# A change to a kernel

A Trainium2 kernel in Tile. Each change is traced through the code before it is run; then its result is given, and at the end why.

## The inputs

From the reference program:

~~~python
D_MODEL = 2048
BATCH = 1
SEQ = 256
DEPTH = 1
GRID_W = 64
GM_GROUPS = 8
GM_HEAD = 128
GM_WIDTH = GM_GROUPS * GM_HEAD
CHUNK = 128
NA_HEADS = 16
NA_HEAD_DIM = 64
NA_WIDTH = NA_HEADS * NA_HEAD_DIM
NA_KR = 8
NA_KC = 16
N_BRANCH = 2
IN_COLS = 2 * GM_WIDTH + 3 * NA_WIDTH + N_BRANCH * D_MODEL
D_FF = 5504
CONV_W = 3
RMS_EPS = 1e-6
LN_EPS = 1e-5
NEG_INF = -1e30
kernel_name = "hybrid_gmlp_natten_convffn_encoder"
_drawn_inputs = setup_inputs
def setup_inputs(seed: int = 0) -> dict:
    key = jax.random.key(seed)
    ks = jax.random.split(key, 17)
    f32 = jnp.float32
    n = lambda k, s: jax.random.normal(k, s, f32)
    return {
        "x": n(ks[0], (BATCH, SEQ, D_MODEL)),
        "norm_mix": 1.0 + 0.1 * n(ks[1], (DEPTH, D_MODEL)),
        "w_in": n(ks[2], (DEPTH, D_MODEL, IN_COLS)) * D_MODEL ** -0.5,
        "gm_ln_g": 1.0 + 0.1 * n(ks[3], (DEPTH, GM_WIDTH)),
        "gm_ln_b": 0.01 * n(ks[4], (DEPTH, GM_WIDTH)),
        "gm_w_s": n(ks[5], (DEPTH, GM_GROUPS, CHUNK, CHUNK)) * CHUNK ** -0.5,
        "gm_b_s": 1.0 + 0.1 * n(ks[6], (DEPTH, GM_GROUPS, CHUNK)),
        "na_rpb": 0.5 * n(ks[7], (DEPTH, NA_HEADS, 2 * NA_KR - 1, 2 * NA_KC - 1)),
        "w_branch": n(ks[8], (DEPTH, GM_WIDTH + NA_WIDTH, D_MODEL)) * GM_WIDTH ** -0.5,
        "w_out": n(ks[9], (DEPTH, D_MODEL, D_MODEL)) * D_MODEL ** -0.5,
        "norm_ffn": 1.0 + 0.1 * n(ks[10], (DEPTH, D_MODEL)),
        "w_up": n(ks[11], (DEPTH, D_MODEL, 2 * D_FF)) * D_MODEL ** -0.5,
        "conv_k": n(ks[12], (DEPTH, CONV_W, 2 * D_FF)) * CONV_W ** -0.5,
        "conv_b": 0.01 * n(ks[13], (DEPTH, 2 * D_FF)),
        "w_down": n(ks[14], (DEPTH, D_FF, D_MODEL)) * D_FF ** -0.5,
        "norm_final": 1.0 + 0.1 * n(ks[15], (D_MODEL,)),
    }
def setup_inputs(seed=0):
    import zlib
    import numpy as np
    out = dict(_drawn_inputs(seed))
    spreads = {}
    factors = {'gm_ln_b': 8.0, 'conv_b': 8.0}
    for name, (base, spread) in spreads.items():
        noise = np.random.default_rng([zlib.crc32(name.encode()), seed]).standard_normal(out[name].shape)
        drawn = base * np.exp(spread * noise) if base else spread * noise
        out[name] = __import__('jax').numpy.asarray(drawn.astype(out[name].dtype))
    for name, factor in factors.items():
        out[name] = (out[name] * factor).astype(out[name].dtype)
    return out
~~~

## The kernel

This version passes the check below. Parts that the changes do not touch are left out, as marked.

~~~python
from contextlib import ExitStack
import concourse.bass as bass
import concourse.tile as tile
from concourse import mybir
from concourse._compat import with_exitstack
from concourse.masks import make_identity
F32 = mybir.dt.float32
F32R = mybir.dt.float32r
AF = mybir.ActivationFunctionType
OP = mybir.AluOpType
AX = mybir.AxisListType
PSUM = bass.MemoryType.PSUM
T = 256
D = 2048
NT = T // 128
KD = D // 128
# ... lines 17 to 20 left out
DFF = 5504
NF = DFF // 128
# ... lines 23 to 26 left out
ROWS = T // 64
NBLK = 4
WIN = 32
WIN0 = (0, 8, 24, 32)
UNION = 40
HPG = 4
RUN = (ROWS - 1) * RPB_C + WIN
RMS_EPS = 1e-6
# ... lines 35 to 41 stand in the diff
LINE = 64
LOW_AT = 56
# ... lines 44 to 49 stand in the diff
TURN_X2 = ((3, 5), (2, 4))
def weight_stream():
    groups, order = {}, []
    def add(key, kind, w, pieces):
        groups[key] = (kind, w, pieces)
        order.extend([key] * len(pieces))
    def by_two(row0, nk, *blocks):
        return [([row0 + k for k in range(k0, min(k0 + 2, nk))], blocks) for k0 in range(0, nk, 2)]
    def nat(key, w, row0, nk, c0):
        add(key, "nat", w, by_two(row0, nk, (c0, 512)))
    def qk(j):
        add(("qk", j), "ws", "w_in", by_two(0, KD, (Q0 + j * 256, 256), (K0 + j * 256, 256)))
    def wide(key, w, c0, tiles):
        add(key, "wide", w, [([k], ((c0, 1024),)) for k in tiles])
    def gate(br, j):
        nat(("gate", br, j), "w_in", 0, KD, (GA0, GB0)[br] + j * 512)
    def branch(br, j):
        nat(("branch", br, j), "w_branch", br * 8, 8, j * 512)
    add(("vg",), "wide", "w_in", [([k], (("x", T), (V0, 1024))) for k in range(KD)])
    for j in range(2):
        add(("u", j), "ws", "w_in", by_two(0, KD, (U0 + j * 512, 512)))
    for j in range(2):
        nat(("va", j), "w_in", 0, KD, VA0 + j * 512)
# ... lines 73 to 81 left out
        branch(1, j)
    for br in range(2):
        wide(("gates", br), "w_in", (GA0, GB0)[br] + 1024, range(KD))
    for j in (2, 3):
        branch(0, j)
        branch(1, j)
    for j in range(2):
        wide(("out", j), "w_out", j * 1024, range(KD))
    for n, (f0, f1) in enumerate(FF_BLOCKS):
        for f in range(f0, f1, 2):
            nb = min(2, f1 - f) * 128
            add(("up", f), "ws", "w_up", by_two(0, KD, (f * 128, nb), (DFF + f * 128, nb)))
        for j in range(2):
            wide(("down", n, j), "w_down", j * 1024, down_tiles(n))
    return groups, order
def down_tiles(n):
    f0, f1 = FF_BLOCKS[n]
    return list(range(f0, f1))
def weight_pieces():
    groups, order = weight_stream()
    out, count, at = [], {}, 0
    for key in order:
        _, w, pieces = groups[key]
        tiles, blocks = pieces[count.get(key, 0)]
        count[key] = count.get(key, 0) + 1
        cols = sum(n for _, n in blocks)
        out.append((key, w, tiles, blocks, at, cols))
        at += 128 * len(tiles) * cols
    return out, at
def packed_weights(arrays):
    import numpy as np
    pieces, total = weight_pieces()
    flat = np.empty(total, np.float32)
    for _, w, tiles, blocks, at, cols in pieces:
        d = flat[at:at + 128 * len(tiles) * cols].reshape(128, len(tiles), cols)
        for k, t in enumerate(tiles):
            c = 0
            for c0, cn in blocks:
                rows = slice(t * 128, (t + 1) * 128)
                d[:, k, c:c + cn] = arrays["x"][0, :, rows].T if c0 == "x" else arrays[w][0, rows, c0:c0 + cn]
# ... lines 122 to 124 left out
def trunk_kernel(ctx, tc, x, weights, vectors, ln_g, ln_b, w_s_turned, b_s, rpb, norm_final, out):
    nc = tc.nc
    ctx.enter_context(tc.manual_schedule())
    def pool(name, side="left", bufs=1, space=None):
        kw = {} if space is None else {"space": space}
        st = ExitStack()
        p = st.enter_context(tc.tile_pool(name=name, bufs=bufs, side=side, reuse_waits="tile", **kw))
        return p, st
    def keep(name, side="left", bufs=1, space=None):
        p, st = pool(name, side, bufs, space)
        ctx.push(st)
        return p
    psum = keep("psum", space=PSUM)
    const = keep("const")
    wpool = keep("weights")
# ... lines 140 to 145 stand in the diff
    spare = list(range(8))
    def bank():
        n = spare.pop(0)
        banks[n] = psum.tile([128, 512], F32, name=f"bank{n}")
        return banks[n]
    def free(*ps):
        for p in ps:
            n = [m for m, b in banks.items() if b is p][0]
            banks[n] = None
            spare.append(n)
    pieces, _ = weight_pieces()
    kinds = {key: g[0] for key, g in weight_stream()[0].items()}
    size_of = {key: len(g[2]) for key, g in weight_stream()[0].items()}
    starts = {}
    for i, p in enumerate(pieces):
        starts.setdefault(p[0], i)
    raw_free = [(wpool, f"wraw{n}") for n in range(RAW)]
    start_free = []
    unit_free = [(wpool, n) for n in range(UNITS[0])]
# ... lines 165 to 170 stand in the diff
    cur = [0]
    def at(i, f):
        tasks.setdefault(i, []).append(f)
    def run_tasks(i):
# ... lines 175 to 187 stand in the diff
            slot = slots.pop(0)
            w = slot[0].tile([128, size if i < KD else BLOCK], F32, name=slot[1])
# ... lines 190 to 198 stand in the diff
        l = slot[0].tile([128, BLOCK + LINE], F32R, name=f"wlo{slot[1]}")[:, low_at:low_at + BLOCK]
        units[key] = (h, l, slot)
        return h, l
# ... lines 202 to 209 stand in the diff
        half_free.extend((p, n) for n in range(HALVES))
    def fewer_units():
        gone.append(fx["p"])
        for free_list in (unit_free, half_free):
            free_list[:] = [slot for slot in free_list if slot[0] is not fx["p"]]
    def high(h, w):
        nc.scalar.activation(h, w, AF.Copy)
    def low(l, w, h):
        nc.vector.tensor_sub(l, w, h.bitcast(F32))
    def split_first(i):
        def go():
            h, l = unit(i)
            w = raw[i][0]
            x, g, dst = w[:, :T], gmix[:, i:i + 1], xT[i]
            if i == 0:
                nc.vector.tensor_scalar(dst[:, 0, :], x, g, None, op0=OP.mult)
            else:
                nc.scalar.activation(dst[:, 0, :], x, AF.Copy, scale=g)
            nc.vector.scalar_tensor_tensor(dst[:, 1, :], x, g, dst[:, 0, :].bitcast(F32), op0=OP.mult,
                                           op1=OP.subtract)
            parts = ((0, 512), (512, 1024)) if i < EARLY else ((0, 1024),)
            for c0, c1 in parts:
                high(h[:, c0:c1], w[:, T + c0:T + c1])
                low(l[:, c0:c1], w[:, T + c0:T + c1], h[:, c0:c1])
            raw_done(i)
        return go
    def split_piece(i):
        if i < KD:
            return split_first(i)
        def go():
            size, key = len(pieces[i][2]) * pieces[i][5], pieces[i][0]
# ... lines 241 to 248 stand in the diff
        def plain():
            r0, r1 = raw[i][0], raw[i + 1][0]
            slot = half_free.pop(0)
            h, l = (slot[0].tile([128, 512], F32R, name=f"half_{p}{slot[1]}") for p in ("hi", "lo"))
            halves[i] = (h, l, slot)
            hb, lb = unit((i, "b"))
# ... lines 255 to 261 stand in the diff
            nc.vector.tensor_add(r0[:, c0], r0[:, c0], r0[:, c1])
            nc.vector.tensor_add(r0[:, c1], r0[:, c1], r1[:, c1])
            nc.vector.tensor_add(r1[:, c1], r1[:, c1], r0[:, c0])
            nc.vector.tensor_add(r1[:, c0], r1[:, c0], r1[:, c1])
            high(ht, r0)
            low(lt, r0, ht)
            raw_done(i)
        def last():
            r1 = raw[i + 1][0]
            h, l = unit((i, "s"))
            high(h, r1)
            low(l, r1, h)
            raw_done(i + 1)
        return plain, summed, last
    seven = {}
    queue = []
# ... lines 278 to 283 stand in the diff
                i += 2
            else:
                queue.append((i, 1, 0, split_piece(i)))
                i += 1
    def prepare(n):
        while queue and queue[0][0] <= n and queue[0][1] <= len(unit_free) and queue[0][2] <= len(half_free):
            queue.pop(0)[3]()
    def begin(i):
        cur[0] = i
        load()
        prepare(i + AHEAD - 1)
        run_tasks(i)
    def spread_products(ps, first, n, size, acts, m, long):
        last = size - 1
        def highs(n):
            h = units[first + n][0]
            tiles = len(pieces[first + n][2])
            for k in range(tiles):
                for b, p in enumerate(ps):
# ... lines 303 to 305 left out
        def lows(n):
            l = units[first + n][1]
            for k in range(len(pieces[first + n][2])):
                for b, p in enumerate(ps):
                    c = k * m + b * 128
                    nc.tensor.matmul(p[:, :T], l[:, c:c + 128], acts(2 * n + k)[:, 0, :], start=False, stop=False)
# ... lines 312 to 316 left out
        if not long:
            unit_done(first + n)
        elif n % 2:
            unit_done(first + n - 1)
            unit_done(first + n)
# ... lines 322 to 327 left out
    def first_step(key, acts, done):
        box = {}
        def step(i):
            n, last = i - starts[key], i == starts[key] + size_of[key] - 1
            if n == 0:
                box["ps"] = [bank() for _ in range(4)]
            h, l, _ = units[i]
            for c in range(2):
                cs = slice(c * 512, (c + 1) * 512)
                for b in range(NT):
                    p, (xh, xl) = box["ps"][2 * b + c], acts(n, b)
                    nc.tensor.matmul(p, xh, h[:, cs], start=n == 0, stop=False)
                    nc.tensor.matmul(p, xl, h[:, cs], start=False, stop=False)
                for b in range(NT):
                    nc.tensor.matmul(box["ps"][2 * b + c], acts(n, b)[0], l[:, cs], start=False, stop=last)
            unit_done(i)
            if last:
                done(box["ps"], i + 1)
        return step
    def nat_step(key, acts, done):
        box = {}
        def step(i):
            n, last = i - starts[key], i == starts[key] + size_of[key] - 1
            if n == 0:
                box["ps"] = [bank() for _ in range(NT)]
            h, l, _ = units[i]
            tiles = len(pieces[i][2])
            for b in range(NT):
                for k in range(tiles):
# ... lines 357 to 359 left out
                    three_products(box["ps"][b], x, (h[:, c], l[:, c]), n == 0 and k == 0, last and k == tiles - 1)
            unit_done(i)
            if last:
                done(box["ps"], i + 1)
        return step
    def ws_step(key, acts, done):
        box = {}
        def step(i):
            n, last = i - starts[key], i == starts[key] + size_of[key] - 1
            m = pieces[i][5]
            if n == 0:
                box["ps"] = [bank() for _ in range(m // 128)]
            spread_products(box["ps"], starts[key], n, size_of[key], acts, m, key[0] == "up")
            if last:
                done(box["ps"], i + 1)
        return step
    def wide_step(key, acts, sevens, rest, done, by_block=0, fresh=None):
        n0, size = starts[key], size_of[key]
        tiles = [pieces[n0 + n][2][0] for n in range(size)]
        firsts = [n for n in range(size) if n0 + n in seven]
# ... lines 380 to 383 left out
        while n < size:
# ... lines 385 to 390 left out
        for u in uses:
            left[u] = left.get(u, 0) + 1
# ... lines 393 to 396 left out
        def product(u, x, w):
            start = u not in opened
            opened.add(u)
            left[u] -= 1
            three_products(p(u), x, w, start, left[u] == 0)
        def combine(i):
            nu = fx["p"].tile([128, 512], F32, name="comb0")
            nv = None if fresh else fx["p"].tile([128, 512], F32, name="comb1")
            def one():
                nc.scalar.activation(nu, p(1), AF.Copy)
                rest(0, 0, nu, OP.add)
                nc.vector.tensor_sub(nu, nu, p(6))
                nc.vector.tensor_sub(nv, nu, p(7))
                free(p(1), p(6), p(7))
            def two():
                rest(0, 1, nu, OP.subtract)
                rest(0, 1, p(5), OP.add)
                rest(1, 0, nv, OP.add)
            def three():
                rest(1, 1, nv, OP.subtract)
                rest(1, 1, p(5), OP.add)
                free(p(5))
            def one_fresh():
                nc.scalar.activation(fresh(0, 0), p(1), AF.Copy)
                nc.vector.tensor_sub(nu, fresh(0, 0), p(6))
                nc.vector.tensor_sub(fresh(1, 0), nu, p(7))
                free(p(1), p(6), p(7))
            def two_fresh():
                nc.vector.tensor_sub(fresh(0, 1), p(5), nu)
                nc.vector.tensor_sub(fresh(1, 1), p(5), fresh(1, 0))
                free(p(5))
            if fresh:
                at(i + 1, one_fresh)
                at(i + 2, two_fresh)
                return
            for n, f in enumerate((one, two, three)):
                at(i + (2, 3, 3)[n] if by_block else i + 1 + n, f)
        def step(i):
            n = i - n0
            c0, c1 = slice(0, 512), slice(512, 1024)
            if n in firsts:
                k = tiles[n]
                h, l, _ = halves[i]
                hb, lb, _ = units[i, "b"]
                product(1, acts(k, 0), (h, l))
                product(2, acts(k + 1, 0), (hb[:, c0], lb[:, c0]))
                product(3, sevens(k)[3], (hb[:, c1], lb[:, c1]))
                half_free.append(halves.pop(i)[2])
                unit_done((i, "b"))
            elif n - 1 in firsts:
# ... lines 447 to 450 left out
                product(5, S[0], (ht[:, c0], lt[:, c0]))
                product(7, S[2], (ht[:, c1], lt[:, c1]))
                unit_done((i - 1, "t"))
                product(6, S[1], (hs[:, c1], ls[:, c1]))
                product(4, acts(k + 1, 1), (hs[:, c0], ls[:, c0]))
                unit_done((i - 1, "s"))
                if n - 1 == firsts[-1]:
                    combine(i)
            elif n < size - by_block:
# ... lines 460 to 463 left out
                unit_done(i)
            elif n == size - 1:
                rows = range(size - by_block, size)
                def products(q, b, c0, c1, first):
                    for m in rows:
                        h, l, _ = units[n0 + m]
                        three_products(q, acts(tiles[m], b), (h[:, c0:c1], l[:, c0:c1]), first and m == rows[0],
# ... lines 471 to 484 left out
                for m in range(size - by_block, size):
                    unit_done(n0 + m)
            if n == size - 1 and not by_block:
# ... lines 488 to 491 left out
    def finish_tasks():
        i = cur[0] + 1
        while any(tasks.values()):
# ... lines 495 to 499 left out
    xs = xin.tile([128, NT, D], F32)
    start_free.extend((xin, f"start{n}") for n in range(4))
    def load_rows(t):
        nc.sync.dma_start(xs[:, t, :], x[0, t * 128:(t + 1) * 128, :])
    vec = const.tile([128, 2 * KD + 8 * NF], F32)
# ... lines 505 to 511 stand in the diff
        nc.scalar.activation(one, one, AF.Sqrt)
    sqrt_ready()
    wake = bank()
    def keep_awake(n):
        for _ in range(n):
# ... lines 517 to 519 left out
    def rstd(name, ssum, n, eps):
        w = ssum.shape[-1]
# ... lines 522 to 524 left out
        nc.vector.tensor_scalar(a, ssum, 1.0 / n, float(eps), op0=OP.mult, op1=OP.add)
# ... lines 526 to 529 left out
        nc.vector.tensor_scalar(s, s, -0.5, 1.5, op0=OP.mult, op1=OP.add)
        nc.vector.tensor_mul(r, r, s)
        return r
    def bcast_cols(name, r):
        rb = const.tile([128, T], F32, name=name)
# ... lines 535 to 538 left out
        nc.scalar.activation(rb, p[:, :T], AF.Copy)
        free(p)
        return rb
    def split_pair(p, dsts, gs, part=(0, 1)):
        for kk in part:
            nc.scalar.activation(dsts[kk][:, 0, :], p[:, kk * T:(kk + 1) * T], AF.Copy,
                                 scale=1.0 if gs is None else gs[:, kk:kk + 1])
        for kk in part:
            hi, lo, v = dsts[kk][:, 0, :].bitcast(F32), dsts[kk][:, 1, :], p[:, kk * T:(kk + 1) * T]
            if gs is None:
                nc.vector.tensor_sub(lo, v, hi)
            else:
                nc.vector.scalar_tensor_tensor(lo, v, gs[:, kk:kk + 1], hi, op0=OP.mult, op1=OP.subtract)
# ... lines 552 to 554 left out
    xT = [hpool.tile([128, 2, T], F32R, name=f"h{k}") for k in range(KD)]
    yT = [ypool.tile([128, 2, T], F32R, name=f"y{k}") for k in range(KD)]
# ... lines 557 to 559 left out
    def ev_vg():
        def done(ps, i):
            G = gm_pool["p"]
            gm_pool["v"] = [G.tile([128, GMW], F32, name=f"vg{b}") for b in range(NT)]
            gm_pool["sum"] = const.tile([128, NT, 2], F32, name="vsum")
            def gelu(t, j):
                nc.scalar.activation(gm_pool["v"][t][:, j * 512:(j + 1) * 512], ps[2 * t + j], AF.Gelu_apprx_tanh,
                                     scale=st1["r"][:, t:t + 1], accum_out=gm_pool["sum"][:, t, j:j + 1])
                free(ps[2 * t + j])
# ... lines 569 to 572 left out
    def ln_stats():
        i = cur[0]
# ... lines 575 to 579 left out
        su = gm_pool["sum"]
# ... lines 581 to 583 left out
        def squares(t):
            for c in range(2):
                nc.scalar.activation(junk, gm_pool["v"][t][:, c * 512:(c + 1) * 512], AF.Square,
# ... lines 587 to 604 left out
    def ev_u(j):
        def done(ps, i):
            G = gm_pool["p"]
            if j == 0:
                gm_pool["u"] = [G.tile([128, T], F32, name=f"u{b}") for b in range(8)]
            us = combine(ps)
            for b in range(4):
                nc.vector.tensor_mul(us[b], us[b], st1["rb"])
            def act():
                for b in range(4):
                    nc.scalar.activation(gm_pool["u"][j * 4 + b], us[b], AF.Gelu_apprx_tanh)
            at(i + 1, act)
# ... lines 617 to 629 stand in the diff
        return outs
    def mix(g):
        p = bank()
        for t in range(NT):
            nc.tensor.matmul(p[:, t * 128:(t + 1) * 128], gm_pool["v"][t][:, g * 128:(g + 1) * 128],
                             gm_pool["wsT"][:, g, :], start=True, stop=True)
        y = gm_pool["p"].tile([128, T], F32, name="ya", bufs=1)
# ... lines 637 to 642 left out
    def ev_va(j):
        def done(ps, i):
            A = at_pool["p"]
            va = A.tile([128, NT, 512], F32, name="va", bufs=1)
            for t in range(NT):
                nc.scalar.activation(va[:, t, :], ps[t], AF.Copy, scale=st1["r"][:, t:t + 1])
            free(*ps)
            def windows(r):
                for b in range(NBLK):
                    c0 = (r % 2) * 64 + WIN0[b]
                    nc.gpsimd.dma_start(at_pool["v"][r * WIN:(r + 1) * WIN, b, j * 512:(j + 1) * 512],
                                        va[c0:c0 + WIN, r // 2, :])
# ... lines 655 to 661 left out
    def ev_qk(j):
        def done(ps, i):
            a = combine(ps)
            rows_of = (slice(0, 64), slice(64, 128))
            def spread(b):
                A = at_pool["p"]
# ... lines 668 to 672 left out
                for s in range(2):
                    own, oth = rows_of[s], rows_of[1 - s]
                    qs = A.tile([128, T], F32R, name=f"qs{s}")
                    ks = A.tile([128, T], F32R, name=f"ks{s}")
                    nc.scalar.activation(packed(qs[own]), in_blocks(q[own]), AF.Copy)
                    nc.scalar.activation(ks[own], k[own], AF.Copy)
                    nc.scalar.activation(ks[oth], k[own], AF.Copy)
                    nc.vector.tensor_sub(packed(qs[oth]), in_blocks(q[own]), packed(qs[own]).bitcast(F32))
                    nc.vector.tensor_sub(KL[s][own], k[own], ks[own].bitcast(F32))
                    Q.append(qs)
                    K.append(ks)
# ... lines 684 to 688 left out
    def bias_start(i, g):
        A = at_pool["p"]
        runs = []
        def load(b, r):
            t, half = divmod(b, 2)
            if b % 2 == 0 and r == 0:
                runs.append(A.tile([128, HPG, 128], F32, name=f"run{t}"))
            nc.gpsimd.dma_start(
                runs[t][half * 64 + r:half * 64 + 64:ROWS, :, :RUN],
                bass.AP(tensor=rpb.tensor,
                        offset=rpb.offset + (g * HPG * RPB_R + ROWS + r) * RPB_C + WIN0[b] - 16 * b,
                        ap=[[1, 16], [RPB_R * RPB_C, HPG], [1, RUN]]))
        def keep_window(b):
            t, half = divmod(b, 2)
            own = slice(half * 64, (half + 1) * 64)
            bias = at_pool["bias", g][own, t]
            low = {0: 7, NBLK - 1: 23}.get(b, 15)
            high = {0: 22, NBLK - 1: 38}.get(b, 30)
            sides = [(1, -4 * low, 0, 16 if b == NBLK - 1 else WIN), (-1, 4 * high + 3, 16 if b == 0 else 0, WIN)]
# ... lines 708 to 714 left out
            for h in range(HPG):
                run = runs[t][own, h]
# ... lines 717 to 730 left out
    def attend(hp, i):
        A = at_pool["p"]
        box = {}
        def scores():
# ... lines 735 to 745 left out
            for s in range(2):
                for half in range(2):
                    own = slice(half * 64, (half + 1) * 64)
# ... lines 749 to 835 left out
    def turn_m(j):
        if j == 0:
            mg["mp"], mg["m_st"] = pool("mT", "left")
            mg["mT"] = [mg["mp"].tile([128, 2, T], F32R, name=f"m{k}") for k in range(KD)]
        g = mg[1, j]
        for k2 in range(2):
            p = bank()
            for kk in range(2):
                c = k2 * 2 + kk
                for t in range(NT):
                    nc.tensor.transpose(p[:, kk * T + t * 128:kk * T + (t + 1) * 128],
# ... lines 847 to 849 left out
            if any(k // 2 in o for o in OUT_SEVEN):
                f = mg["mp"].tile([128, 4, 128], F32, name="sums", bufs=2)
                nc.scalar.activation(f, p.rearrange("p (a t) -> p a t", a=4), AF.Copy)
                mg["s", k] = sums_in_place(f, mg["mp"].tile([128, 2, 4, 128], F32R, name=f"s{k}"), cur[0] + 1)
            free(p)
    def x_sums(k):
        f = fx["p"].tile([128, 4, 128], F32, name="sums")
# ... lines 857 to 859 left out
        mg["x", k] = sums_in_place(f, fx["p"].tile([128, 2, 4, 128], F32R, name=f"s{k}"), cur[0])
# ... lines 861 to 877 left out
    def four_sums(z, first):
        return [(z[:, 0, first + n, :], z[:, 1, first + n, :]) for n in (1, 2, 0, 3)]
    rs = {}
    def into_x2(j):
        def go(t, c, v, op):
            x2 = rs["x2"][:, t, j * 1024 + c * 512:j * 1024 + (c + 1) * 512]
            nc.vector.tensor_tensor(x2, x2, v, op=op)
        return go
    def add_rest(p, t, j):
        x2 = rs["x2"]
# ... lines 888 to 890 left out
    def ev_out(j):
        def done(p, t, c, i):
            q = 2 * j + c
            v = add_rest(p, t, q)
            nc.scalar.activation(junk, v, AF.Square, accum_out=rs["ss"][:, t, q:q + 1])
# ... lines 896 to 901 left out
    def norm2():
        s = const.tile([128, NT], F32, name="ss2")
        nc.vector.tensor_reduce(s, rs["ss"], axis=AX.X, op=OP.add)
        r = rstd("n2", s, D, RMS_EPS)
        at(cur[0] + 3, lambda: rs.__setitem__("rb", bcast_cols("rb2", r)))
    def turn_x2(j):
        x2 = rs["x2"]
        for k2 in range(2):
            p = bank()
            for kk in range(2):
                c = j * 4 + k2 * 2 + kk
                for t in range(NT):
                    nc.tensor.transpose(p[:, kk * T + t * 128:kk * T + (t + 1) * 128],
                                        x2[:, t, c * 128:(c + 1) * 128], ident)
            k = j * 4 + k2 * 2
            for kk in range(2):
# ... lines 918 to 924 stand in the diff
    def ev_up(f0, nb):
        blk, pair = pair_of(f0)
# ... lines 927 to 939 stand in the diff
                    nc.vector.scalar_tensor_tensor(v[:, 1:], u[:, :T - 1], ck[:, 0, ch:ch + 1], v[:, 1:],
                                                   op0=OP.mult, op1=OP.add)
                    nc.vector.scalar_tensor_tensor(v[:, :T - 1], u[:, 1:], ck[:, 2, ch:ch + 1], v[:, :T - 1],
                                                   op0=OP.mult, op1=OP.add)
                at(cur[0] + 1, lambda: gate(b, c[0][1], c[1][1]))
            def gate(b, g, v):
                nc.scalar.activation(g, g, AF.Silu)
                o = full[:, 0:2, :][:, ::-1, :] if b == 0 else full[:, 2:4, :]
                nc.vector.tensor_mul(o, g.rearrange("p (a t) -> p a t", a=2), v.rearrange("p (a t) -> p a t", a=2))
                if b == n - 1:
                    at(cur[0] + 1, split)
            def split():
                c0, c1 = (1, 8) if with_sums else (0, 2 * n)
                kind = "s" if with_sums else "a"
                own = len([p for p in range(pair) if (p in FF_SEVEN[blk]) == with_sums])
                z = ff["a"].tile([128, 2, c1 - c0, 128], F32R, name=f"{kind}{own}")
                m = min(c1, 4) - c0
# ... lines 957 to 963 stand in the diff
            if n > 1:
                at(i + 3, lambda: conv(1))
        return done
    def down_acts(f, b):
        blk, pair = pair_of(f)
        z = ff[blk, pair]
        whole = (f - FF_BLOCKS[blk][0]) % 2 == 0 and f == FF_BLOCKS[blk][1] - 1
        n = {(0, 0): 1, (0, 1): 0, (1, 0): 2, (1, 1): 3}[(f - FF_BLOCKS[blk][0]) % 2, b]
        if pair in FF_SEVEN[blk] and not whole:
            n -= 1
        return z[:, 0, n, :], z[:, 1, n, :]
    def down_sums(f):
        return four_sums(ff[pair_of(f)], 3)
    fin = {}
    def add_down(p, t, j):
        v = add_rest(p, t, j)
        nc.scalar.activation(junk, v, AF.Square, accum_out=fin["ss"][:, t, j:j + 1])
    def ev_down(n, j):
        def done(p, t, c, i):
            q = 2 * j + c
            if n < len(FF_BLOCKS) - 1:
                add_rest(p, t, q)
                return
            if j == 1:
                finish(p, t, q)
                return
            add_down(p, t, q)
            v = rs["x2"][:, t, q * 512:(q + 1) * 512]
            nc.vector.tensor_mul(v, v, fin["g", q])
        return done
    def finish(p, t, q):
        x2, ss = rs["x2"], fin["ss"]
        v = x2[:, t, q * 512:(q + 1) * 512]
        if (t, q) == (1, 2):
            root(0, ss[:, 0, 3:4])
            scaled(0, 0, 1024, nc.scalar, nc.sync)
        if (t, q) == (1, 3):
            add_rest(p, t, q)
            nc.scalar.activation(junk[:, :256], v[:, :256], AF.Square, accum_out=ss[:, 1, 3:4])
            return
        add_down(p, t, q)
        if (t, q) == (0, 3):
            nc.vector.tensor_mul(x2[:, 0, 1024:1536], x2[:, 0, 1024:1536], fin["g", 2])
# ... lines 1007 to 1010 left out
    def last_quarter(p):
        v, s = rs["x2"][:, 1, 1792:], const.tile([128, 1], F32, name="ss_q")
        nc.vector.tensor_add(v, p, v)
        nc.scalar.activation(junk[:, :256], v, AF.Square, accum_out=s)
        first_squares(1)
        part = fin["part", 1]
        nc.vector.scalar_tensor_tensor(part, fin["ss"][:, 1, 3:4], -4.0 / D, part, op0=OP.mult, op1=OP.add)
# ... lines 1018 to 1022 left out
    def first_squares(t):
        part = fin["part", t] = const.tile([128, 1], F32, name=f"part{t}")
        nc.vector.tensor_reduce(part, fin["ss"][:, t, 0:3], axis=AX.X, op=OP.add)
        nc.vector.tensor_scalar(part, part, -4.0 / D, -4.0 * RMS_EPS, op0=OP.mult, op1=OP.add)
    def root(t, s):
        a, r, q, e, both = (const.tile([128, 1], F32, name=f"{n}3{t}") for n in "arqeb")
        nc.vector.tensor_scalar(a, s, -4.0 / D, fin["part", t], op0=OP.mult, op1=OP.add)
# ... lines 1030 to 1032 left out
        nc.vector.tensor_scalar(both, e, 3.0, r, op0=OP.add, op1=OP.mult)
        fin["r", t] = both
    def scaled(t, c0, c1, engine, queue):
        v, r = rs["x2"][:, t, c0:c1], fin["r", t]
        if engine is nc.scalar:
            nc.scalar.activation(v, v, AF.Copy, scale=r)
        elif c1 <= 1024 or c1 == 1536 and t == 0:
            nc.vector.tensor_scalar(v, v, r, None, op0=OP.mult)
        else:
            nc.vector.scalar_tensor_tensor(v, v, r, fin["g", c0 // 512], op0=OP.mult, op1=OP.mult)
        queue.dma_start(out[0, t * 128:(t + 1) * 128, c0:c1], v)
# ... lines 1044 to 1049 left out
    steps = {("vg",): first_step(("vg",), of_tiles(xt), ev_vg())}
    for j in range(2):
        steps["u", j] = ws_step(("u", j), xt, ev_u(j))
        steps["va", j] = nat_step(("va", j), xt, ev_va(j))
    for j in range(4):
        steps["qk", j] = ws_step(("qk", j), xt, ev_qk(j))
        for br in range(2):
            if j < 2:
                steps["gate", br, j] = nat_step(("gate", br, j), xt, ev_gate(br, j))
            steps["branch", br, j] = nat_step(("branch", br, j), lambda k, br=br: yT[br * 8 + k], ev_branch(br, j))
    for j in range(2):
        seven.update({starts["gates", j] + 2 * p: p for p in GATE_SEVEN[j]})
        seven.update({starts["out", j] + 2 * p: p for p in OUT_SEVEN[j]})
        steps["gates", j] = wide_step(("gates", j), of_tiles(xt), lambda k: mg["x", k], None,
                                      ev_gates(j), fresh=gates_tile(j))
        steps["out", j] = wide_step(("out", j), of_tiles(lambda k: mg["mT"][k]), lambda k: mg["s", k],
                                    into_x2(j), ev_out(j))
    for n in range(len(FF_BLOCKS)):
        for j in range(2):
            key = ("down", n, j)
            seven.update({starts[key] + 2 * p: p for p in FF_SEVEN[n]})
    for n, (f0, f1) in enumerate(FF_BLOCKS):
        for f in range(f0, f1, 2):
            steps["up", f] = ws_step(("up", f), lambda k: rs["h", k], ev_up(f, min(2, f1 - f)))
        for j in range(2):
# ... lines 1075 to 1080 stand in the diff
    xsq = const.tile([128, NT, 4], F32)
    def x_stats(t, c):
        nc.scalar.activation(junk, xs[:, t, c * 512:(c + 1) * 512], AF.Square, accum_out=xsq[:, t, c:c + 1])
    def x_norm():
        s = const.tile([128, NT], F32, name="ss1")
        nc.vector.tensor_reduce(s, xsq, axis=AX.X, op=OP.add)
# ... lines 1087 to 1098 left out
    preload[18] = [lambda: nc.sync.dma_start(gm_pool["wsT"], w_s_turned)]
    preload[22] = [lambda: nc.sync.dma_start(vec[:, KD:], vectors[:, KD:])]
    for n, (dst, src) in enumerate(((gm_pool["g"], ln_g), (gm_pool["b"], ln_b),
                                    (gm_pool["bs"].rearrange("p a b -> p (a b)"), b_s))):
        preload[19 + n] = [lambda dst=dst, src=src: nc.sync.dma_start(
            dst, bass.AP(tensor=src.tensor, offset=src.offset, ap=[[0, 128], [1, GMW]]))]
    before = {}
    def firstattention():
# ... lines 1107 to 1109 left out
        at_pool["kl"] = [A.tile([128, T], F32R, name=f"kl{s}") for s in range(2)]
# ... lines 1111 to 1119 left out
    def close_attention():
# ... lines 1121 to 1124 left out
        for n, k in enumerate(sorted({2 * p for g in GATE_SEVEN for p in g})):
            at(cur[0] + 2 + 2 * n, lambda k=k: x_sums(k))
# ... lines 1127 to 1133 left out
    rs["ss"] = const.tile([128, NT, 4], F32, name="ss_2")
    def firstx2():
# ... lines 1136 to 1139 left out
        rs["x2"] = xp.tile([128, NT, D], F32, name="x2")
        for t in range(NT):
            nc.gpsimd.dma_start(rs["x2"][:, t, :], x[0, t * 128:(t + 1) * 128, :])
        p, f_st = pool("seven", "right")
        ctx.push(f_st)
        more_units(p)
    at(starts["out", 0] + 2, firstx2)
    def firstff():
        mg["m_st"].close()
        ff["a"], fa_st = pool("act")
        ctx.push(fa_st)
# ... lines 1151 to 1156 stand in the diff
    def load_fin():
        for j in range(4):
            fin["g", j] = hpool.tile([128, 512], F32, name=f"h{2 + j}")
            nc.gpsimd.dma_start(fin["g", j], bass.AP(tensor=norm_final.tensor, offset=norm_final.offset + j * 512,
                                                     ap=[[0, 128], [1, 512]]))
    end = len(FF_BLOCKS) - 1
    at(starts["down", end, 0] + 6, load_fin)
    at(starts["down", end, 1], sqrt_ready)
    for i, piece in enumerate(pieces):
        key = piece[0]
        if i == starts[key] and key in before:
            before[key]()
        begin(i)
        steps[key](i)
    finish_tasks()
_OUTS = [((1, 256, 2048), 'float32')]
def kernel(**inputs):
# ... lines 1174 to 1179 left out
    vectors = _np.concatenate([a["norm_mix"][0].reshape(KD, 128), a["norm_ffn"][0].reshape(KD, 128),
                               a["conv_k"][0].reshape(3 * 2 * NF, 128), a["conv_b"][0].reshape(2 * NF, 128)])
    laid_out = {
        "x": a["x"],
        "weights": packed_weights(a),
        "vectors": vectors.T,
# ... lines 1186 to 1194 left out
    for name, v in laid_out.items():
        v = _np.ascontiguousarray(v)
        arrays[f"in_{name}_dram"] = v
        args.append(nc.dram_tensor(f"in_{name}_dram", v.shape, _mybir.dt.from_np(v.dtype), kind="ExternalInput").ap())
    for i, (shape, dtype) in enumerate(_OUTS):
        dt = _mybir.dt.from_np(_np.dtype(dtype))
        args.append(nc.dram_tensor(f"out_{i}_dram", shape, dt, kind="ExternalOutput").ap())
# ... lines 1202 to 1206 left out
~~~

## The check

Each version is built for the chip and then run in the instruction-level simulator with its race detector on. The run must end, and the outputs must be finite and agree with the reference within bounds. A version can fail by a data race, a semaphore race, a deadlock, NaN or inf, wrong values, a read of memory that it has not written, or a refusal by the build. The simulator fills memory that was never written with NaN and refuses most reads of bytes that still belong to an earlier tile. Tile gives a tile its slot at its first write; tiles of one tag take their slots in the order in which the code first writes them, while other ready work may be reordered; a deadlock over slots is found when the kernel is built. The race detector takes semaphore waits and drains, with what follows from them, as order. Queue order serves between TensorE's matmuls and transposes, except in the row-tile case below; on another engine it does not order a compute instruction's write after an earlier compute instruction's read, whatever the distance. It also counts as data races, when nothing orders them, two engines on one PSUM bank and 32-partition quadrant, reads included; two matmuls from different row tiles of one tiling mode into one bank and quadrant; and two Pool instructions in which different Q7 cores both read or both write the same 16 partitions, the cores being counted from each operand's start partition. A wait on an engine's compute instruction covers its earlier compute instructions. Most reads of SBUF or PSUM bytes last written under another tensor's name are refused, padding included.

## Change 1, to the kernel above

~~~diff
--- before.py
+++ after.py
@@ -35,7 +35,9 @@
 LN_EPS = 1e-5
 BLOCK = 1024
 AHEAD = 5
-RAW, UNITS, HALVES = 5, (4, 2), 1
+RAW = 5
+UNITS = (4, 2)
+HALVES = 1
 WAKE = 20
 EARLY = 4
 SPLIT = 3
@@ -44,6 +46,10 @@
 FF_BLOCKS = ((0, 22), (22, 43))
 FF_SEVEN = ((3, 5, 7), (2, 4, 6))
 LAST = 4
+LEND = 2
+BACK = 6
+PRE = (((1, 2, 5, 8, 9, 12, 13, 18),) * 2, ((1, 2, 3, 6, 7, 10, 11, 15),) * 2)
+PRE_PLACES = (2, 5)
 GATE_SEVEN = ((2, 4, 6), (2, 4, 6))
 OUT_SEVEN = ((3, 5), (3, 5))
 TURN_M = (4, 7, 2, 1)
@@ -140,6 +146,7 @@
     tmp = keep("tmp")
     hpool = keep("hT")
     ypool, y_st = pool("yT", "right")
+    dram = keep("low", space=bass.MemoryType.DRAM)
     junk = tmp.tile([128, 512], F32, name="junk")
     const.tile([128, 48], F32, name="line")
     banks = {n: None for n in range(8)}
@@ -165,6 +172,8 @@
     half_free = []
     raw, units, halves, fx = {}, {}, {}, {}
     n_loaded = [0]
+    early, in_dram = {}, {}
+    loads = []
     tasks = {}
     preload = {}
     first = {}
@@ -175,13 +184,13 @@
         while tasks.get(i):
             tasks[i].pop(0)()
     def load():
-        while n_loaded[0] < len(pieces):
-            i = n_loaded[0]
+        while n_loaded[0] < len(loads):
+            i, again = loads[n_loaded[0]]
             slots = start_free if i < KD else raw_free
             if not slots:
                 return
             n_loaded[0] += 1
-            for f in preload.pop(i, ()):
+            for f in () if again else preload.pop(i, ()):
                 f()
             _, _, tiles, _, off, cols = pieces[i]
             size = len(tiles) * cols
@@ -190,9 +199,9 @@
             for c0, c1 in ((0, 768), (768, 1280)) if i < SPLIT else ((0, size),):
                 nc.sync.dma_start(w[:, c0:c1], bass.AP(tensor=weights.tensor, offset=weights.offset + off + c0,
                                                        ap=[[size, 128], [1, c1 - c0]]))
-            raw[i] = (w, slot)
+            raw[("early", i) if again else i] = (w, slot)
     def raw_done(i):
-        (start_free if i < KD else raw_free).append(raw.pop(i)[1])
+        (start_free if isinstance(i, int) and i < KD else raw_free).append(raw.pop(i)[1])
     def unit(key, low_at=0):
         slot = unit_free.pop(0)
         h = slot[0].tile([128, BLOCK], F32R, name=f"whi{slot[1]}")
@@ -202,8 +211,16 @@
     gone = []
     def unit_done(key):
         slot = units.pop(key)[2]
-        if slot[0] not in gone:
+        if slot[0] not in gone and slot not in gone:
             unit_free.append(slot)
+    def lend(slot):
+        if slot in gone:
+            gone.remove(slot)
+        unit_free.append(slot)
+    def take_back(slot):
+        gone.append(slot)
+        if slot in unit_free:
+            unit_free.remove(slot)
     def more_units(p):
         fx["p"] = p
         unit_free.extend((p, UNITS[0] + n) for n in range(UNITS[1]))
@@ -241,8 +258,23 @@
             h, l = unit(i, LOW_AT if kinds[key] == "ws" else 0)
             w = raw[i][0]
             high(h[:, :size], w[:, :size])
-            low(l[:, :size], w[:, :size], h[:, :size])
+            if i in in_dram:
+                nc.gpsimd.dma_start(l[:, :size], in_dram[i])
+            else:
+                low(l[:, :size], w[:, :size], h[:, :size])
             raw_done(i)
+        return go
+    def make_early(i):
+        def go():
+            key = ("early", i)
+            h, l = unit(key)
+            w = raw[key][0]
+            high(h, w)
+            low(l, w, h)
+            raw_done(key)
+            in_dram[i] = dram.tile([128, BLOCK], F32R, name=f"low{i}")
+            nc.gpsimd.dma_start(in_dram[i], l)
+            at(cur[0] + 1, lambda: unit_done(key))
         return go
     def sums(i):
         c0, c1 = slice(0, 512), slice(512, 1024)
@@ -255,7 +287,10 @@
             high(h, r0[:, c0])
             high(hb, r1)
             low(l, r0[:, c0], h)
-            low(lb, r1, hb)
+            if i + 1 in in_dram:
+                nc.gpsimd.dma_start(lb, in_dram[i + 1])
+            else:
+                low(lb, r1, hb)
         def summed():
             r0, r1 = raw[i][0], raw[i + 1][0]
             ht, lt = unit((i, "t"))
@@ -278,6 +313,10 @@
     def plan():
         i = 0
         while i < len(pieces):
+            for e in early.get(i, ()):
+                queue.append((i, 1, 0, make_early(e)))
+                loads.append((e, True))
+            loads.extend((n, False) for n in ((i, i + 1) if i in seven else (i,)))
             if i in seven:
                 plain, summed, last = sums(i)
                 queue.extend([(i, 1, 1, plain), (i + 1, 1, 0, summed), (i + 1, 1, 0, last)])
@@ -505,7 +544,6 @@
     gmix, gffn = vec[:, :KD], vec[:, KD:2 * KD]
     ck = vec[:, 2 * KD:].rearrange("p (j f) -> p j f", j=4)
     nc.scalar.dma_start(gmix, vectors[:, :KD])
-    load()
     one = const.tile([128, 1], F32)
     nc.vector.memset(one, 1.0)
     def sqrt_ready():
@@ -617,13 +655,13 @@
             for b in range(4):
                 at(i + 3 + b, lambda g=j * 4 + b: mix(g))
         return done
-    def combine(ps):
+    def combine(ps, room=None):
         outs = []
         bs = []
         for p in ps:
             t = tmp.tile([128, T], F32, name="tb", bufs=3)
             nc.scalar.activation(t, p[:, T:], AF.Copy)
-            a = tmp.tile([128, T], F32, name="ta", bufs=6)
+            a = room.pop(0) if room else tmp.tile([128, T], F32, name="ta", bufs=6)
             nc.vector.tensor_add(a, p[:, :T], t)
             outs.append(a)
         free(*ps)
@@ -918,7 +956,7 @@
                 rs["h", k + kk] = hpool.tile([128, 2, T], F32R, name=f"h{k + kk}")
             split_pair(p, (rs["h", k], rs["h", k + 1]), gffn[:, k:k + 2])
             free(p)
-    ff = {}
+    ff = {"lent": sum(UNITS)}
     def pair_of(f):
         n = [n for n, (f0, f1) in enumerate(FF_BLOCKS) if f0 <= f < f1][0]
         return n, (f - FF_BLOCKS[n][0]) // 2
@@ -927,13 +965,15 @@
         with_sums = nb == 2 and pair in FF_SEVEN[blk]
         def done(ps, i):
             n = nb
-            a = combine(ps)
-            full = ff["p"].tile([128, 4, 128], F32, name="full", bufs=2)
+            spare = [ff["p"].tile([128, BLOCK + more], F32, name=f"w{k}{ff['lent']}")[:, :BLOCK].rearrange(
+                "p (a t) -> p a t", a=4) for k, more in (("hi", 0), ("lo", LINE))]
+            a = combine(ps, [spare[1][:, k] for k in range(2 * n)])
+            full = fx["p"].tile([128, 4, 128], F32, name=f"comb{pair % 2}")
             def conv(b):
                 c = []
-                for u, ch in ((a[b], f0 + b), (a[n + b], NF + f0 + b)):
+                for k, (u, ch) in enumerate(((a[b], f0 + b), (a[n + b], NF + f0 + b))):
                     nc.vector.tensor_mul(u, u, rs["rb"])
-                    v = ff["p"].tile([128, T], F32, name="tc", bufs=4)
+                    v = spare[0][:, 2 * b + k]
                     nc.scalar.activation(v, u, AF.Identity, scale=ck[:, 1, ch:ch + 1], bias=ck[:, 3, ch:ch + 1])
                     c.append((u, v, ch))
                 for u, v, ch in c:
@@ -957,7 +997,7 @@
                 split_tokens(full[:, c0:c0 + m], z[:, :, :m])
                 ff[blk, pair] = z
                 if with_sums:
-                    s = ff["p"].tile([128, 4, 128], F32, name="sums")
+                    s = junk.rearrange("p (a t) -> p a t", a=4)
                     token_sums(full, s)
                     at(cur[0] + 1, lambda: split_tokens(s, z[:, :, m:]))
             at(i + 1, lambda: conv(0))
@@ -1075,6 +1115,11 @@
             end = n == len(FF_BLOCKS) - 1
             steps["down", n, j] = wide_step(("down", n, j), down_acts, down_sums, into_x2(j), ev_down(n, j),
                                             LAST if end and j == 1 else 0)
+    for n, (f0, f1) in enumerate(FF_BLOCKS):
+        places = [starts["up", f] + c for f in range(f0, f1, 2) for c in PRE_PLACES]
+        made = [starts["down", n, j] + k for j in range(2) for k in PRE[n][j]]
+        for m, i in enumerate(made):
+            early.setdefault(places[m * len(places) // len(made)], []).append(i)
     plan()
     for t in range(NT):
         preload[8 + t] = [lambda t=t: load_rows(t)]
@@ -1151,6 +1196,11 @@
         def firstconv():
             ff["p"], conv_st = pool("conv", "right")
             ctx.push(conv_st)
+            spare = (ff["p"], ff["lent"])
+            for n, (f0, f1) in enumerate(FF_BLOCKS):
+                at(starts["down", n, 0] + LEND, lambda: lend(spare))
+                if n:
+                    at(starts["up", f0] + 1 - BACK, lambda: take_back(spare))
         at(starts["up", 0] + 3, firstconv)
     before["up", 0] = firstff
     fin["ss"] = const.tile([128, NT, 4], F32, name="ss_3")
~~~

### Trace

1. The diff, hunk by hunk.
   - Constants: `RAW`, `UNITS`, `HALVES` keep their values. `LEND=2`, `BACK=6`, `PRE` and `PRE_PLACES` are new.
   - `dram` pool "low"; one tile `low{i}` [128,1024] F32R for each early piece.
   - `load` walks `loads`, which holds (piece, again); `raw` gains keys `("early", i)`.
   - `raw_done` sends early keys to `raw_free`.
   - `unit_done`, `lend`, `take_back`: a single slot may be in `gone`.
   - `split_piece`, `sums`: the low part may come by DMA from DRAM. `make_early` produces it.
   - `plan` queues the early items and builds `loads`; the first `load()` is removed.
   - `combine(ps, room)`: the sums may go into given views.
   - `ff["lent"]` = sum((4,2)) = 6.
   - `ev_up`: `spare` tiles named `whi6` and `wlo6` in `ff["p"]` replace `ta` and `tc`; `full` moves to `comb0`/`comb1` in `fx["p"]`; the sums move to `junk`.
   - `early` is filled from `places`; `firstconv` schedules `lend` and `take_back`.

2. Removed `load()`. `loads` is filled by `plan()`, and the first `begin(0)` calls `load()` before `prepare`. The removed call would have found an empty list. Nothing depends on it.

3. Raw order. For a place i, `plan` appends the early piece and then i (or i, i+1) to `loads`, and the queue has the same order. Buffers are therefore freed in load order. All five raw slots can be filled before a `prepare`, and a pair needs two. A pair is never split by an early item, because places lie in "up" groups while pairs lie in "down" groups. This closes.

4. DRAM lows. `make_early` writes `low` into l, stores l to `in_dram[i]`, and frees the unit one step later. Made pieces belong to the "down" groups of the same block; the last place of block 0 has index 15*22//16 = 20, which is up group f=20 plus 2, before that block's down starts. The store precedes the load in code, and both name the same DRAM tile, so the dependency is tracked. For `plain`, `in_dram[i+1]` fits `lb` [128,1024]: PRE[0] has 13 = 2*6+1, but pair 6 is not in FF_SEVEN[0] = (3,5,7), so 13 is an ordinary piece. Any early piece used as a single has size 1024. Both operands are F32R, and the DMA is issued from GpSimd between SBUF and DRAM, which is legal.

5. `junk` as the sums buffer. It is [128,512] F32, viewed as 4x128. `token_sums` writes it, and `split_tokens` reads it one step later. Its other writers are the `Square` activations of the out and last down phases. Pairs with sums are 3, 5, 7 and 2, 4, 6, none of them last in its block, so no square comes in between. Closed.

6. `full` as `comb{pair % 2}`. The same tag returns after two groups, 16 steps later, while its last use is about 5 steps after `done`. The down `combine` takes `comb0` only after the last pair of sevens, at down+15. Closed.

7. Views of the spare pair in ordinary trips. `spare[1][:, k]` for k=0..3 gives four [128,256] sums, and `spare[0][:, 2*b+k]` four conv results. `a p` with a=4 makes 4*256 = 1024 columns, matching BLOCK. Successive groups are 8 steps apart. With D' = last step + 1, conv(0) runs at D'+1, its gate at D'+2, conv(1) at D'+3, its gate at D'+4. All uses end before the next `done` at D'+7. `firstconv` runs at up0+3, before the first `done` at up0+7.

8. Question: is the spare pair idle when it is lent? Take D = `starts["down", 0, 0]`. Block 0 is (0,22), so its last group is f=20 with nb=2. Its `done` gets i=D. `at(i + 1, lambda: conv(0))` is D+1, and `at(i + 3, lambda: conv(1))` is D+3. The gate of b=1, which reads the views, is at D+4. The loan is `at(starts["down", n, 0] + LEND, ...)`, which is D+2. The slot enters `unit_free` while conv(1) and gate(1) are not yet emitted.

9. Question: does anyone pop it before D+4? `begin(i)` runs `prepare(i + 4)` and then the tasks. Six units exist. The last early item of block 0, queued at D-6, is prepared about D-10 and freed at the next step, so it is no longer held.
   - begin(D-1): D-2 and D-1 are held, D..D+3 are prepared, so all six are used. The step frees D-2 and D-1: free = [a,b].
   - begin(D): D+4 takes a. The step frees D's unit: [b,c].
   - begin(D+1): D+5 takes b. Then [c,d].
   - begin(D+2): D+6 is the first seven pair (2*3). `plain` takes c, leaving [d]. The lend gives [d,spare], and the step gives [d,spare,e].
   - begin(D+3): `prepare(D+7)` runs `summed`, which takes d, and `last`, which takes spare.
   `last` calls `unit((i, "s"))`, so tiles `whi6` and `wlo6` are made in `ff["p"]`, and `high(h, r1)` then `low(l, r1, h)` write them at once in code order.

10. After that, `run_tasks(D+3)` runs conv(1): `tensor_mul(u, u, rs["rb"])` on the old `wlo6`, and `activation(v, ...)` into the old `whi6`. Both tags have bufs=1. The new `whi6` takes its slot at its first write, the `high` on ScalarE, which needs the old tile released. The release needs all accessors, among them the conv(1) activation, which stands later on the same ScalarE queue, and gate(1) one step later. With `manual_schedule` the code order stands. The new write waits for an instruction behind it, and that instruction cannot pass it. It is a cycle over slots.

11. Could the names keep them apart? The unit names are `whi{slot[1]}` with slot[1]=6 in `ff["p"]`, and the spare's are `w{k}{ff['lent']}` with 6 in the same pool. They share one tag, as the loan intends. The cycle stands.

12. Other end of the loan. In block 1 the last group has nb=1, so its gate is at down+2 and there is no conv(1). `take_back` at up22-5 runs after `prepare(up22-1)`, so later pieces do not get the slot. That side closes.

13. Weighing. The DRAM lows, `junk`, `full` and the return of the slot hold. The loan at D+2 precedes conv(1) at D+3 and gate(1) at D+4 of a two-tile group, and the FIFO list hands the slot to `last` at D+3 before conv(1) is emitted. The order is fixed by the code, so the fault does not depend on timing. The forecast is a slot deadlock found at the build.

Verdict before the run: it deadlocks (chance of passing: 6 in 100).

### Result

The version deadlocked.

~~~text
DeadlockException: Deadlock detected!
Tile whi6_8431 (needed by I-8433, InstActivation from kernel.py::233) is waiting for a slot of tag 'whi6' (without tag= or offset=, a tile's tag is its name) of pool 'conv' (bufs=1); all of that tag's slots are held by whi6_8336.
Tile wraw3_8457 (needed by I-8458, InstDMACopy from kernel.py::200) is waiting for a slot of tag 'wraw3' (without tag= or offset=, a tile's tag is its name) of pool 'weights' (bufs=1); all of that tag's slots are held by wraw3_8306.
If the tiles on a line above must be live at the same time, raise bufs= for their tag or give some of them another tag.
  line 1252, in kernel: with _tile.TileContext(nc) as tc:
~~~

## Trying a fix

Steps 8 to 10 found it: `whi6_8431`, wanted by the activation I-8433, is the lent unit, and `whi6_8336` is the spare pair that `conv(1)` and its gate still use. The `wraw3_8457` line is likely a consequence. The loan must follow that gate; `LEND` alone sets its place.

~~~diff
--- before.py
+++ after.py
@@ -47,5 +47,5 @@
 FF_SEVEN = ((3, 5, 7), (2, 4, 6))
 LAST = 4
-LEND = 2
+LEND = 4
 BACK = 6
 PRE = (((1, 2, 5, 8, 9, 12, 13, 18),) * 2, ((1, 2, 3, 6, 7, 10, 11, 15),) * 2)
~~~

At D+4 the loan and the last gate run in one `run_tasks`, and only the next `begin` can pop a unit, so every use of the old pair is emitted first. Until then six units suffice: `summed` and `last` take the two free at D+3. In block 1 the second `plain` waits for its half until down+5, where three units are free. A fault in left-out lines or a race that the deadlock hid remains the main risk. Chance of passing: 85 in 100.

The patched version passed the check.

The run confirms the later loan in both blocks, which share `LEND`; the patched version was not run on a chip. It cures the fault by emitting the last gate before the slot can be popped, and gives up two steps of the loan in each block; block 1, whose last gate is at down+2, did not need that. The try says that the loan must follow the gate, which is too strict: in the task list of D+4 the loan, scheduled by `firstconv`, stands before the gate. What must follow the gate is the first `begin` that can pop the slot. The count of free units in the forecast was borne out only as far as the build found no deadlock.

## Why change 1 failed

The deciding rule, from the message and the code: a tag with one slot cannot start a new tile before its holder's last use, and where `manual_schedule` fixes the code order, as here, the order is a deadlock if one of those uses stands behind the waiting write on its queue or depends on work that does. Before the change the sums had tag `ta` with `bufs=6` and the conv results `tc` with `bufs=4`; no weight unit shared a tag with them, so deferred tasks could not stand behind a unit that took their slot.

On a chip. The build stops while the instructions are being ordered, so no program exists and nothing reaches a chip.

The trace in hindsight. Steps 8 to 10 decided it, and they hold; the free list recounts the same, with six units from `UNITS` (4, 2). Steps 11 and 12 hold too: the message puts the shared tag in pool `conv`, and f=42 has one tile, so a loan at down+4 is late enough in block 1. Two side remarks are too narrow, without effect: step 3 places the pairs only in "down" groups, though `seven` also holds pairs of "gates" and "out" (none lies in an "up" group), and step 5 leaves out the `Square` writers of `junk` in `x_stats` and `squares`, long before the "up" groups. The `down+15` of step 6 holds for block 0 only: in block 1 the last pair of sevens starts at down+12, so `combine` is called at down+13, still well after the last `split` of `full` at down+3. The patched version keeps the DRAM lows, the sums in `junk`, `full` as `comb{pair % 2}` and the return of the slot, so its pass agrees with steps 4, 5, 6 and 12. The bodies of `token_sums` and `split_tokens`, on which step 5 rests, are not printed.

To carry over. When a change lends scratch tiles to a pool of weight slots by tag, list the step at which the last deferred task on the old tile is emitted, for the last group before each loan. Compare it with the first step whose prepare-ahead can pop the lent slot, counting that preparation runs before the tasks of its step.
